# A change to a kernel

A Trainium2 kernel in Tile. Each change is traced through the code before it is run; then its result is given, and at the end why.

## The inputs

From the reference program:

~~~python
D_MODEL = 1024
BATCH = 1
SEQ = 512
DEPTH = 2
N_EVEN = (DEPTH + 1) // 2
N_ODD = DEPTH // 2
GLA_HEADS = 4
GLA_DK = 64
GLA_DV = 128
GLA_GATE_RANK = 16
GLA_GATE_TAU = 16.0
GLA_CHUNK = 64
DSA_HEADS = 4
DSA_HEAD_DIM = 128
IDX_HEADS = 8
IDX_DIM = 64
DSA_TOPK = 256
POOL_WINDOWS = (2, 4, 8, 16)
POOL_GROUPS = 4
POOL_CH = 128
SB_HEADS = 4
SB_HEAD_DIM = 128
BLOCK_Q = 128
ROPE_THETA = 10000.0
NORM_EPS = 1e-6
D_FF = ((8 * D_MODEL + 3 * 256 - 1) // (3 * 256)) * 256
AB_SPLITS = (GLA_HEADS * GLA_DK, GLA_HEADS * GLA_DK, GLA_HEADS * GLA_DV, GLA_GATE_RANK,
             GLA_HEADS * GLA_DV,
             DSA_HEADS * DSA_HEAD_DIM, DSA_HEADS * DSA_HEAD_DIM, DSA_HEADS * DSA_HEAD_DIM,
             IDX_HEADS * IDX_DIM, IDX_DIM, IDX_HEADS)
AB_IN = sum(AB_SPLITS)
D_MIX_AB = GLA_HEADS * GLA_DV + DSA_HEADS * DSA_HEAD_DIM
CD_SPLITS = (POOL_GROUPS * POOL_CH, SB_HEADS * SB_HEAD_DIM, SB_HEADS * SB_HEAD_DIM,
             SB_HEADS * SB_HEAD_DIM)
~~~

The reference program's inputs, by name, type and shape:

~~~text
x: float32 [1, 512, 1024]
c: float32 [1, 1024]
positions: int32 [1, 512]
ada_w: float32 [2, 1024, 6144]
ada_b: float32 [2, 6144]
mix_norm: float32 [2, 1024]
ffn_norm: float32 [2, 1024]
ffn_w1: float32 [2, 1024, 5632]
ffn_w2: float32 [2, 2816, 1024]
ab_w_in: float32 [1, 1024, 3672]
gla_gate_up: float32 [1, 16, 256]
gla_gate_b: float32 [1, 256]
gla_out_norm: float32 [1, 128]
dsa_q_norm: float32 [1, 128]
dsa_k_norm: float32 [1, 128]
ab_w_out: float32 [1, 1024, 1024]
cd_w_in: float32 [1, 1024, 2048]
pool_w: float32 [1, 4, 128, 128]
pool_scale: float32 [1, 512]
sb_q_norm: float32 [1, 128]
sb_k_norm: float32 [1, 128]
cd_w_out: float32 [1, 1024, 1024]
~~~

## The kernel

This version passes the check below. Parts that the changes do not touch are left out, as marked.

~~~python
import math
import numpy as np
import concourse.bass as bass
import concourse.tile as tile
from concourse import mybir
from concourse._compat import with_exitstack
F32 = mybir.dt.float32
F32R = mybir.dt.float32r
BF16 = mybir.dt.bfloat16
I32 = mybir.dt.int32
AF = mybir.ActivationFunctionType
ALU = mybir.AluOpType
PSUM = bass.MemoryType.PSUM
P = 128
T = 512
D = 1024
KD = D // P
NTB = T // P
FF = 2816
# ... lines 20 to 28 left out
def _consts():
    parts = []
    def add(name, a):
        a = np.broadcast_to(np.asarray(a, np.float32), (P, np.asarray(a).shape[-1]))
        KC[name] = (sum(q.shape[1] for q in parts), a.shape[1])
        parts.append(a)
    i = np.arange(P)
    add("ident", np.eye(P))
    add("ones", np.ones((P, P)))
    half = 10000.0 ** (-(np.arange(64) / 64))
    add("frow", half[None, :])
    q = 10000.0 ** (-(np.arange(32) / 32))
    col = q[i % 32] * np.where(i % 64 < 32, -1.0, 1.0)
    add("fcol", col[:, None])
    add("halfpi", np.full((1, 1), math.pi / 2))
    add("addmask", np.where(i[None, :] <= i[:, None], 0.0, NEG))
    add("topmask", np.where(i[None, :] <= i[:, None], 0.0, FLOOR))
    gm = ((i[:, None] <= i[None, :]) & (i[:, None] // 64 == i[None, :] // 64)).astype(np.float32)
    add("gmask", np.concatenate([gm, gm], axis=1))
    add("strict", (i[:, None] < i[None, :]).astype(np.float32))
    add("tri", (i[:, None] >= i[None, :]).astype(np.float32))
    add("sel", np.stack([i < 64, i >= 64], axis=1))
    t = np.arange(16)
    add("icnt", np.concatenate([1.0 / np.minimum(t + 1.0, w) for w in (2, 4, 8, 16)])[None, :])
    return np.ascontiguousarray(np.concatenate(parts, axis=1).astype(np.float32))
_KC = _consts()
# ... lines 55 to 61 stand in the diff
    G = nc.gpsimd
    mm = nc.tensor.matmul
    const = ctx.enter_context(tc.tile_pool(name="const", bufs=1))
    rawp = ctx.enter_context(tc.tile_pool(name="rawp", bufs=2))
    adap = ctx.enter_context(tc.tile_pool(name="adap", bufs=2))
    wp = ctx.enter_context(tc.tile_pool(name="wp", bufs=4))
    hp = ctx.enter_context(tc.tile_pool(name="hp", bufs=4))
    gatep = ctx.enter_context(tc.tile_pool(name="gatep", bufs=1))
    heap = ctx.enter_context(tc.tile_pool(name="heap", bufs=HEAP))
    tiny = ctx.enter_context(tc.tile_pool(name="tiny", bufs=8))
    pp = ctx.enter_context(tc.tile_pool(name="pp", bufs=8, space=PSUM))
    ET = mybir.EngineType
    MANUAL = {ET.PE, ET.Activation, ET.DVE, ET.Pool}
    ctx.enter_context(tc.manual_schedule(engines={ET.PE}))
    uid = [0]
    def nm(s):
        uid[0] += 1
        return f"{s}_{uid[0]}"
    def slot(dt=F32, w=512, name="s"):
        return heap.tile([P, w], dt, tag="s", name=nm(name))
    def bank(name="b"):
        return pp.tile([P, 512], F32, tag="b", name=nm(name))
    def small(w=1, name="t"):
        return tiny.tile([P, w], F32, tag=f"t{w}", name=nm(name))
    def ada_tile():
        return adap.tile([P, 1024], F32, tag="ada", name=nm("ada"))
    def raw_tile():
        return rawp.tile([P, 2048], F32, tag="raw", name=nm("raw"))
    def whl(w=1024):
        return (wp.tile([P, w], F32R, tag="whi", name=nm("whi")),
                wp.tile([P, w], F32R, tag="wlo", name=nm("wlo")))
    lo_eng = [nc.vector]
    def split(hi, lo, src):
        act(hi, src, AF.Copy)
        lo_eng[0].tensor_tensor(lo, src, hi, op=ALU.subtract)
    def mm3(ps, ah, al, bh, bl, first, last):
        mm(ps, ah, bh, start=first, stop=False)
        mm(ps, ah, bl, start=False, stop=False)
        mm(ps, al, bh, start=False, stop=last)
    def mm3_late(ps, ops):
        n = len(ops)
        for i, (ah, al, bh, bl, w_is_a) in enumerate(ops):
            mm(ps, ah, bh, start=i == 0, stop=False)
            mm(ps, *((ah, bl) if w_is_a else (al, bh)), start=False, stop=False)
        for i, (ah, al, bh, bl, w_is_a) in enumerate(ops):
            mm(ps, *((al, bh) if w_is_a else (ah, bl)), start=False, stop=i == n - 1)
# ... lines 108 to 111 left out
    kt = const.tile([P, kc.shape[1]], F32, name="kt")
    K0 = 2 * P + 66
    nc.scalar.dma_start(kt[:, 0:K0], kc[:, 0:K0])
    prmT = const.tile([P, P + 9], F32, name="prmT")
    nc.scalar.dma_start(prmT, prm)
    prm2T = prmT[:, P:P + 9]
    def K(name):
        o, w = KC[name]
        return kt[:, o:o + w]
    ident = K("ident")
    ones = K("ones")
# ... lines 123 to 125 left out
    G.memset(nhalf, -0.5)
    act(cond, craw, AF.Silu)
    condz = const.tile([P, 8, 32], F32, name="condz")
    G.memset(condz, 0.0)
    V.tensor_copy(condz[:, :, 0:1], cond.unsqueeze(2))
    craw2 = const.tile([P, 16], F32, name="craw2")
    for r in (0, 64):
        nc.gpsimd.dma_start(craw2[r:r + 64], c[0].rearrange("(p j) -> p j", j=16))
    act(cond2, craw2, AF.Silu)
    xh = [[None, None] for _ in range(NTB)]
    def load_x(eng):
        for tb in range(NTB):
            for n in range(2):
                xh[tb][n] = slot(name="x")
                eng.dma_start(xh[tb][n], x[0, tb * P:(tb + 1) * P, n * 512:(n + 1) * 512])
# ... lines 141 to 149 stand in the diff
    MAGIC = 12582912.0
    LIM = 3.1415925
    def sincos(ang, sin_out, cos_out, shape3=None):
        w = ang.shape[-1]
        k = slot(w=w, name="rk")
        V.tensor_scalar(k, ang, 1.0 / (2 * math.pi), MAGIC, ALU.mult, ALU.add)
        yield
        V.tensor_scalar(k, k, -MAGIC, None, ALU.add)
        yield
        for cc in (C1, C2, C3):
            V.scalar_tensor_tensor(ang, k, -cc, ang, ALU.mult, ALU.add)
            yield
        V.tensor_scalar(ang, ang, LIM, -LIM, ALU.min, ALU.max)
        act(sin_out, ang, AF.Sin)
        act(k, ang, AF.Abs)
        act(cos_out, k, AF.Sin, bias=K("halfpi"), scale=-1.0)
        yield
    def ada_mm(ps, rows, j0, j1):
        for j in range(j0, j1):
            g = j % 4
            mm(ps[32 * g:32 * g + 32, :], condz[:, j, :], rows[j], start=j < 4, stop=j >= 4)
    def ada_strip(l, s, acc2, lag):
        src = ada_w[l].rearrange("(p j) n -> p j n", j=8)
        for n in range(2):
            acc = slot(name="acc")
            for q in range(2):
                c0 = s * D + n * 512 + q * 256
                rows = []
                for h in range(2):
                    rt = ada_tile().rearrange("p (j n) -> p j n", j=4)
                    tc.keep_in_program_order(nc.sync.dma_start(rt, src[:, 4 * h:4 * h + 4, c0:c0 + 256]))
                    rows += [rt[:, j] for j in range(4)]
                for _ in range(lag):
                    yield
                ps = bank("ad")
                ada_mm(ps[:, 0:256], rows, 0, 8)
                act(acc[:, q * 256:(q + 1) * 256], ps[:, 0:256], AF.Copy)
            acc2.append(acc)
    def ada_cols(l, s, acc2):
        ps = bank("ac")
        for k in range(8):
            mm(ps[:, k:k + 1], acc2[k // 4][:, (k % 4) * P:(k % 4 + 1) * P], ones[:, 0:1],
               start=True, stop=True)
        V.tensor_tensor(adaT[:, l, s * 8:s * 8 + 8], ps[:, 0:8],
                        prmT[:, l * 48 + s * 8:l * 48 + s * 8 + 8], op=ALU.add)
    def ada_amul(l, which):
        V.scalar_tensor_tensor(amul[:, l, which, :], adaT[:, l, 8 + 24 * which:16 + 24 * which], 1.0,
                               prmT[:, 96 + 16 * which + l * 8:104 + 16 * which + l * 8],
                               ALU.add, ALU.mult)
    def ada_mm(ps, rows, j0, j1):
        for j in range(j0, j1):
            g = j % 4
            mm(ps[32 * g:32 * g + 32, :], condz[:, j, :], rows[j], start=j < 4, stop=j >= 4)
    def ada_strip(l, s, acc2, lag):
        src = ada_w[l].rearrange("(p j) n -> p j n", j=8)
        for n in range(2):
            acc = slot(name="acc")
            for q in range(2):
                c0 = s * D + n * 512 + q * 256
                rows = []
                for h in range(2):
                    rt = ada_tile().rearrange("p (j n) -> p j n", j=4)
                    tc.keep_in_program_order(nc.sync.dma_start(rt, src[:, 4 * h:4 * h + 4, c0:c0 + 256]))
                    rows += [rt[:, j] for j in range(4)]
                for _ in range(lag):
                    yield
                ps = bank("ad")
                ada_mm(ps[:, 0:256], rows, 0, 8)
                act(acc[:, q * 256:(q + 1) * 256], ps[:, 0:256], AF.Copy)
            acc2.append(acc)
    def ada_cols(l, s, acc2):
        ps = bank("ac")
        for k in range(8):
            mm(ps[:, k:k + 1], acc2[k // 4][:, (k % 4) * P:(k % 4 + 1) * P], ones[:, 0:1],
               start=True, stop=True)
        V.tensor_tensor(adaT[:, l, s * 8:s * 8 + 8], ps[:, 0:8],
                        prmT[:, l * 48 + s * 8:l * 48 + s * 8 + 8], op=ALU.add)
    def ada_amul(l, which):
        V.scalar_tensor_tensor(amul[:, l, which, :], adaT[:, l, 8 + 24 * which:16 + 24 * which], 1.0,
                               prmT[:, 96 + 16 * which + l * 8:104 + 16 * which + l * 8],
# ... lines 230 to 237 left out
    def ada_vec(l, s, acc2):
        src = ada_w[l].rearrange("(p j) n -> p j n", j=8)
        for n in range(2):
            c0 = s * D + n * 512
            st = {}
            def begin(c0=c0, st=st):
                st["acc"], st["b"] = slot(name="acc"), slot(name="abrow")
                nc.scalar.dma_start(st["b"][0:1], ada_b[l:l + 1, c0:c0 + 512])
            def load(rt, j, c0=c0):
                tc.keep_in_program_order(nc.sync.dma_start(rt, src[:, j, c0:c0 + 512]))
            def end(st=st):
                acc, b = st["acc"], st["b"]
                V.tensor_tensor(acc[0:1], acc[0:1], b[0:1], op=ALU.add)
                hi, lo = slot(F32R, name="acchi"), slot(F32R, name="acclo")
                V.tensor_copy(hi, acc)
                V.tensor_tensor(lo, acc, hi, op=ALU.subtract)
# ... lines 254 to 256 left out
    def ada_pair(l, s0, acc2):
        src = ada_w[l].rearrange("(p j) n -> p j n", j=16)
        for n in range(2):
            st = {}
            def begin(st=st):
                st["acc"] = slot(name="acc")
                acc2.append(st["acc"])
            def load(rt, j, n=n):
                for v in range(2):
                    c0 = (s0 + v) * D + n * 512
                    tc.keep_in_program_order(nc.sync.dma_start(rt[64 * v:64 * v + 64], src[:, j, c0:c0 + 512]))
            for j in range(16):
                yield j, 16, cond2, st, begin, load, lambda: None
    def ada_stream(rows, ahead=8, per=2):
        rows = list(rows)
        tiles = []
        def fetch(i):
            if i < len(rows):
                tiles.append(slot(name="ar"))
                rows[i][5](tiles[i], rows[i][0])
# ... lines 277 to 280 left out
        for i, (j, nj, cnd, st, begin, _, end) in enumerate(rows):
            if j == 0:
                begin()
                V.tensor_scalar(st["acc"], tiles[i], cnd[:, 0:1], None, ALU.mult)
            else:
                V.scalar_tensor_tensor(st["acc"], tiles[i], cnd[:, j:j + 1], st["acc"], ALU.mult, ALU.add)
# ... lines 287 to 291 left out
    def pair_fin(l, s0, acc2):
        ps = bank("ac")
        for k in range(8):
            mm(ps[:, 2 * k:2 * k + 2], acc2[k // 4][:, (k % 4) * P:(k % 4 + 1) * P], K("sel"),
               start=True, stop=True)
        at = slice(s0 * 8, s0 * 8 + 16)
        V.tensor_tensor(adaT[:, l, at].rearrange("p (v k) -> p k v", v=2),
                        ps[:, 0:16].rearrange("p (k v) -> p k v", v=2),
                        prmT[:, l * 48 + s0 * 8:l * 48 + s0 * 8 + 16].rearrange("p (v k) -> p k v", v=2),
# ... lines 301 to 306 left out
    def gate_bcast(acc2):
        g = gatep.tile([P, D], F32, tag="g", name=nm("gate"))
        for n in range(2):
            ps = bank("gb")
            for i in range(2):
                mm(ps, onesr, acc2[n][i], start=i == 0, stop=i == 1)
            act(g[:, n * 512:(n + 1) * 512], ps, AF.Copy)
        return g
    def rstd(dst, src, n, inv):
        G.tensor_scalar(dst, src, inv, EPS, ALU.mult, ALU.add)
        G.tensor_tensor(dst, dst, nhalf[:, 0:n], op=ALU.pow)
    def norm_tb(tb):
        ss = small(2, "ss")
        for n in range(2):
            junk = slot(BF16, name="junk")
            act(junk, xh[tb][n], AF.Square, accum_out=ss[:, n:n + 1])
        r = small(1, "r")
        G.tensor_tensor(r, ss[:, 0:1], ss[:, 1:2], op=ALU.add)
        rstd(r, r, 1, 1.0 / D)
        xn = [slot(name="xn"), slot(name="xn")]
        for n in range(2):
            V.tensor_scalar(xn[n], xh[tb][n], r, None, ALU.mult)
        return xn
    class H:
        pass
    def new_h():
        h = H()
        h.hi = [hp.tile([P, 2, T], F32R, tag="hhi", name=nm("hhi")) for _ in range(4)]
        h.lo = [hp.tile([P, 2, T], F32R, tag="hlo", name=nm("hlo")) for _ in range(4)]
        h.f = {}
        return h
    def h_k(h, l, which, xns, k, t0, hi_act):
        w = P * len(xns)
        tp = bank("tp")
        for i, xn in enumerate(xns):
            nc.tensor.transpose(tp[:, i * P:(i + 1) * P], xn[k // 4][:, (k % 4) * P:(k % 4 + 1) * P], ident)
        if which:
            if k % 2 == 0:
                h.f[k // 2, t0 // 256] = slot(name="hf").rearrange("p (k t) -> p k t", k=2)
            h32 = h.f[k // 2, t0 // 256][:, k % 2]
        else:
            h32 = slot(w=w, name="h32")
        act(h32, tp[:, 0:w], AF.Identity, scale=amul[:, l, which, k:k + 1],
            bias=adaT[:, l, which * 24 + k:which * 24 + k + 1])
        hi = h.hi[k // 2][:, k % 2, t0:t0 + w]
        lo = h.lo[k // 2][:, k % 2, t0:t0 + w]
        if hi_act:
            act(hi, h32, AF.Copy)
        else:
            V.tensor_copy(hi, h32)
        V.tensor_tensor(lo, h32, hi, op=ALU.subtract)
    def hT(h, k, a, b):
        return h.hi[k // 2][:, k % 2, a:b], h.lo[k // 2][:, k % 2, a:b]
    def load_cols(w, c0, n):
        rt = raw_tile()
        r3 = rt[:, 0:8 * n].rearrange("p (k n) -> p k n", k=8)
        nc.sync.dma_start(r3, w.rearrange("(k p) n -> p k n", p=P)[:, :, c0:c0 + n])
        return r3
    def cols_tile(r3, j):
        hi, lo = whl()
# ... lines 367 to 370 left out
    def load_rows(w, k0, nk, c0, n):
        rt = raw_tile()
        r3 = rt[:, 0:nk * n].rearrange("p (k n) -> p k n", k=nk)
        nc.sync.dma_start(r3, w[k0 * P:(k0 + nk) * P, c0:c0 + n].rearrange("(k p) n -> p k n", p=P))
        return r3
    def f1(ps, w3, h, a, b, M=P, late=False):
        if late:
            mm3_late(ps, [(w3[0][:, k, 0:M], w3[1][:, k, 0:M]) + hT(h, k, a, b) + (True,) for k in range(KD)])
            return
        for k in range(KD):
            hh, hl = hT(h, k, a, b)
            mm3(ps, w3[0][:, k, 0:M], w3[1][:, k, 0:M], hh, hl, k == 0, k == KD - 1)
    def f1_pair(w, c0, h):
        r3 = load_cols(w, c0, 256)
        res = []
        for j in range(2):
            w3 = cols_tile(r3, j)
            ps = bank("f1")
# ... lines 389 to 391 left out
    def f2_weights(w, c0):
        ws = []
        for q in range(2):
            r3 = load_rows(w, 4 * q, 4, c0, 512)
            for j in range(2):
                hi, lo = whl()
# ... lines 398 to 401 left out
    def f2_mm(ps, ws, h, tb, k0, k1):
        for k in range(k0, k1):
            hh, hl = hT(h, k, tb * P, (tb + 1) * P)
            hi, lo = ws[k // 2]
            s = slice((k % 2) * 512, (k % 2 + 1) * 512)
            mm3(ps, hh, hl, hi[:, s], lo[:, s], k == 0, k == KD - 1)
    def f2(w, c0, h, done):
        ws = f2_weights(w, c0)
        for half in range(2):
            tbs = (2 * half, 2 * half + 1)
            pss = [bank("f2") for _ in tbs]
# ... lines 413 to 419 left out
    class Pend:
# ... lines 421 to 428 left out
        def over(self, g):
            for _ in g:
# ... lines 431 to 435 left out
        V.tensor_tensor(xh[tb][n], xh[tb][n], tmp, op=ALU.add)
    def out_weights(w, half):
        ws = []
        for q in range(2):
            r3 = load_rows(w, 4 * half + 2 * q, 2, 0, D)
            for j in range(2):
                hi, lo = whl()
# ... lines 443 to 445 left out
    def out_mm(ws, mix, tb, n):
        ps = bank("op")
        for k in range(4):
            s = slice(n * 512, (n + 1) * 512)
# ... lines 450 to 452 left out
    class Mix:
# ... lines 454 to 460 left out
        def at(self, k, tb):
            i, j = (tb, k) if self.by_tb else (k, tb)
            return tuple(q[:, j * P:(j + 1) * P] for q in self.t[i])
    def run(main, *sides, keep=()):
        live = [iter(g) for g in sides]
        for _ in main:
            live = [g for g in live if next(g, "end") != "end"]
            for g in keep:
                next(g, None)
        while live:
            live = [g for g in live if next(g, "end") != "end"]
    def delay(g, n):
        for _ in range(n):
            yield
        yield from g
    def times(g, n):
        g = iter(g)
        while True:
            for _ in range(n):
                if next(g, "end") == "end":
                    return
            yield
    def chain(*gens):
        for g in gens:
            yield from g
    w_ab = ab_w_in[0]
    h0 = new_h()
# ... lines 488 to 581 stand in the diff
    posf = const.tile([P, NTB], F32, name="posf")
    cs = slot(name="cs")
    angk = slot(w=256, name="angk")
    def rot_gen():
        V.tensor_copy(angT, posr)
        yield
        V.tensor_scalar(angT, angT, K("fcol"), None, ALU.mult)
        yield
        yield from sincos(angT, sinT, cosT)
        V.tensor_copy(posf, posi)
        V.tensor_tensor(angk.rearrange("p (t f) -> p t f", f=64),
                        posf.unsqueeze(2).to_broadcast([P, NTB, 64]),
# ... lines 594 to 635 stand in the diff
    sm = slot(name="sm")
    ikr = slot(name="ikr")
    ikh, ikl = slot(F32R, name="ikh"), slot(F32R, name="ikl")
    iqr = []
    iw = const.tile([P, NTB, 8], F32, name="iw")
    gE = []
    gdec = []
    def iq_rope(i):
        t, sq = slot(name="iqr"), slot(name="sw")
        for b in range(2):
            act(sq[b * 32:(b + 1) * 32], acc_ps[i][(b ^ 1) * 32:((b ^ 1) + 1) * 32], AF.Copy)
        for b in range(2, 4):
            o = slice((b ^ 1) * 32, ((b ^ 1) + 1) * 32)
            V.scalar_tensor_tensor(sq[b * 32:(b + 1) * 32], acc_ps[i][o], -1.0, sinT[o], ALU.mult, ALU.mult)
        V.tensor_tensor(sq[0:64], sq[0:64], sinT[0:64], op=ALU.mult)
        V.tensor_tensor(t, acc_ps[i], cosT, op=ALU.mult)
        V.tensor_tensor(t, t, sq, op=ALU.add)
        iqr.append(t)
    iqs = []
    def iq_split(i):
        t = iqr[i]
        for e in range(2):
            a, b = slice(64 * e, 64 * e + 64), slice(64 - 64 * e, 128 - 64 * e)
            s2 = slot(F32R, name="iqs")
            act(s2[a], t[a], AF.Copy)
            V.tensor_tensor(s2[b], t[a], s2[a], op=ALU.subtract)
            iqs.append(s2)
    def small_stuff():
        act(sm[0:112], acc_ps[4][0:112], AF.Copy)
        sw = slot(name="sw")
        act(sw[0:32], acc_ps[4][32:64], AF.Copy)
        V.tensor_copy(sw[32:64], acc_ps[4][0:32])
# ... lines 668 to 673 left out
        iwp = bank("iw")
        for tb in range(NTB):
            nc.tensor.transpose(iwp[:, tb * 8:tb * 8 + 8], sm[64:72, tb * P:(tb + 1) * P], ident[64:72, 64:72])
        V.tensor_scalar(iw.rearrange("p t e -> p (t e)"), iwp[:, 0:32], (8 ** -0.5) * (64 ** -0.5), None, ALU.mult)
        for r in (0, 64):
            act(ikh[r:r + 64], ikr[0:64], AF.Copy)
        for r in (0, 64):
            V.tensor_tensor(ikl[r:r + 64], ikr[0:64], ikh[0:64], op=ALU.subtract)
# ... lines 682 to 688 left out
        for p in range(2):
            pre.append(bank("pre"))
            mm(pre[p], gup[96:112, p * P:(p + 1) * P], sm[96:112, :], start=True, stop=True)
        for p in range(2):
            ga.append(slot(name="ga"))
            act(ga[p], pre[p], AF.Abs, bias=prm2T[:, p:p + 1])
            gm.append(slot(name="gm"))
            V.tensor_scalar(gm[p], pre[p], prm2T[:, p:p + 1], 0.0, ALU.add, ALU.min)
        for p in range(2):
            act(ga[p], ga[p], AF.Exp, scale=-1.0)
        for p in range(2):
            act(ga[p], ga[p], AF.Ln, bias=1.0)
        for p in range(2):
            V.tensor_tensor(gm[p], gm[p], ga[p], op=ALU.subtract)
            gB.append(slot(name="gB"))
            V.tensor_tensor_scan(gB[p], rmask, gm[p], 0.0, ALU.mult, ALU.add)
        for p in range(2):
# ... lines 706 to 708 left out
            V.tensor_tensor(d1[p].rearrange("p (n c) -> p n c", c=64), B3,
                            B3[:, :, 31:32].to_broadcast([P, 8, 64]), op=ALU.subtract)
            V.tensor_tensor(d3[p].rearrange("p (n c) -> p n c", c=64),
                            B3[:, :, 63:64].to_broadcast([P, 8, 64]), B3, op=ALU.subtract)
# ... lines 713 to 715 left out
        for p in range(2):
            e2 = slot(name="ge2")
            dec = const.tile([P, 8], F32, name=nm("gdec"))
            act(e2, d1[p], AF.Exp, scale=-1.0 / 16)
            act(d1[p], d1[p], AF.Exp, scale=1.0 / 16)
            act(d3[p], d3[p], AF.Exp, scale=1.0 / 16)
            act(dec, gB[p].rearrange("p (n c) -> p n c", c=64)[:, :, 63], AF.Exp, scale=1.0 / 16)
            act(gB[p], gB[p], AF.Exp, scale=1.0 / 16)
# ... lines 724 to 731 left out
    def topk():
        for tb in (1, 2, 3):
            n = P * (tb + 1)
            acc = slot(w=n, name="isc")
            for hh in range(8):
                ps = bank("is")
                qs = iqs[hh][:, tb * P:(tb + 1) * P]
                mm(ps[:, 0:n], qs, ikh[:, 0:n], start=True, stop=False)
                mm(ps[:, 0:n], qs, ikl[:, 0:n], start=False, stop=True)
                rl = slot(w=n, name="rl")
                act(rl, ps[:, 0:n], AF.Relu)
                if hh == 0:
                    V.tensor_scalar(acc, rl, iw[:, tb, 0:1], None, ALU.mult)
                else:
                    V.scalar_tensor_tensor(acc, rl, iw[:, tb, hh:hh + 1], acc, ALU.mult, ALU.add)
                if hh % 4 == 3:
                    yield
            V.tensor_tensor(acc[:, tb * P:n], acc[:, tb * P:n], K("topmask"), op=ALU.add)
            iscore.append(acc)
    def select():
        rounds = [(tb, r) for r in range(16) for tb in (3, 2, 1)]
        for i, (tb, r) in enumerate(rounds):
            acc = iscore[tb - 1]
            m8 = small(8, "m8")
            V.max(m8, acc)
            V.match_replace(acc, m8, acc, TAKEN)
            if r == 15:
                V.tensor_scalar(acc, acc, TAKEN_TH, NEG, ALU.is_gt, ALU.mult)
# ... lines 760 to 763 left out
    def in_gla():
        kps = []
        for ps in f1_pair(w_ab, 256, h0):
            t = slot(name="gk")
            act(t, ps, AF.Copy)
            kps.append(t)
            yield
        gq["v"] = [slot(name="gv") for _ in range(NTB)]
        yield from f2(w_ab, 512, h0, lambda tb, ps: act(gq["v"][tb], ps, AF.Copy))
        for p, ps in enumerate(kps):
# ... lines 774 to 778 left out
        for p, ps in enumerate(f1_pair(w_ab, 0, h0)):
# ... lines 780 to 785 left out
        gq["sgr"] = [slot(name="sgr") for _ in range(NTB)]
        yield from f2(w_ab, 1040, h0, lambda tb, ps: act(gq["sgr"][tb], ps, AF.Silu))
    dq = {}
    def rot_tables(norm):
        wr = slot(w=P, name="wr")
        nc.scalar.dma_start(wr, norm[0].partition_broadcast(P))
        Cx, Sx = slot(name="Cx"), slot(name="Sx")
        C4 = Cx.rearrange("p (t j f) -> p t j f", t=NTB, j=2)
        S4 = Sx.rearrange("p (t j f) -> p t j f", t=NTB, j=2)
        cos3 = cs[:, 0:256].rearrange("p (t f) -> p t f", f=64)
        sin3 = cs[:, 256:512].rearrange("p (t f) -> p t f", f=64)
        for j in range(2):
            wj = wr[:, j * 64:(j + 1) * 64].unsqueeze(1).to_broadcast([P, NTB, 64])
            wo = wr[:, (1 - j) * 64:(2 - j) * 64].unsqueeze(1).to_broadcast([P, NTB, 64])
# ... lines 800 to 805 left out
    def head_rstd(raw, dst):
        ss = small(4, "hss")
        for hh in range(4):
            junk = slot(BF16, w=P, name="junk")
            act(junk, raw[:, hh * P:(hh + 1) * P], AF.Square, accum_out=ss[:, hh:hh + 1])
        rstd(dst, ss, 4, 1.0 / P)
    def qk_rope(tabs, is_q, outs, pend):
        Cx, Sx = tabs
        def done(tb, ps):
            rw = slot(name="qraw")
            act(rw, ps, AF.Copy)
            r = small(4, "qr")
# ... lines 818 to 830 left out
            if is_q:
                ns = const.tile([P, 8], F32, name=nm("qsc"))
# ... lines 833 to 835 left out
            else:
                for hh in range(4):
                    act(a3[:, hh], a3[:, hh], AF.Copy, scale=r[:, hh:hh + 1])
            pend.add(lambda: transpose4(a, outs, tb, None))
        return done
    def transpose4(a, outs, tb, scale):
        tp = bank("tp")
        for hh in range(4):
            nc.tensor.transpose(tp[:, hh * P:(hh + 1) * P], a[:, hh * P:(hh + 1) * P], ident)
        kw = {} if scale is None else {"scale": scale}
        if outs[0] == "tb":
            act(outs[1][tb], tp, AF.Copy, **kw)
        else:
            for hh in range(4):
                act(outs[1][hh][:, tb * P:(tb + 1) * P], tp[:, hh * P:(hh + 1) * P], AF.Copy, **kw)
    def in_dsa():
        dq["q"] = [slot(name="dqT") for _ in range(4)]
        dq["k"] = [slot(name="dkT") for _ in range(4)]
        dq["v"] = [slot(name="dv") for _ in range(NTB)]
        pend = Pend(3)
        yield from f2(w_ab, 2064, h0, qk_rope(rot_tables(dsa_k_norm), False, ("head", dq["k"]), pend))
        yield from pend.over(f2(w_ab, 1552, h0, qk_rope(rot_tables(dsa_q_norm), True, ("tb", dq["q"]), pend)))
        yield from pend.over(f2(w_ab, 2576, h0, lambda tb, ps: act(dq["v"][tb], ps, AF.Copy)))
# ... lines 859 to 861 left out
    def gla_state():
# ... lines 863 to 868 left out
        for t2 in range(2):
            tp = bank("tp")
            for i in range(2):
                for p in range(2):
                    tb = 2 * t2 + i
                    nc.tensor.transpose(tp[:, i * 256 + p * P:i * 256 + (p + 1) * P],
# ... lines 875 to 877 left out
        gst.append(slot(name="gst").rearrange("p (c q n) -> p c q n", c=2, q=2))
        for tb in range(NTB):
# ... lines 880 to 905 left out
    def gla_out():
# ... lines 907 to 916 left out
        def sB(tb):
            y = slot(name="gy")
            ss = small(4, "gss")
# ... lines 920 to 937 left out
            for hh in range(4):
                ob = obs[hh % 2][:, hh // 2 * P:(hh // 2 + 1) * P]
                junk = slot(BF16, w=P, name="junk")
# ... lines 941 to 948 left out
        def sC(tb):
            y = ys.pop(tb)
            tp = bank("tp")
# ... lines 952 to 966 left out
    def dsa():
        units = [(tb, hh) for tb in range(NTB) for hh in range(4)]
        stt = {}
        def s1(u):
# ... lines 971 to 976 left out
            V.tensor_tensor_reduce(out=t, in0=lg[:, 0:n], in1=addm[tb][:, 0:n], op0=ALU.add, op1=ALU.max,
                                   scale=1.0, scalar=-3.4e38, accum_out=mx)
# ... lines 979 to 987 left out
        def s2(u):
# ... lines 989 to 991 left out
            tp = bank("tp")
# ... lines 993 to 1020 left out
    for s_ in (2, 3, 4):
# ... lines 1022 to 1037 left out
        ps = bank("gb")
        mm(ps, ones, ada0[2][n], start=True, stop=True)
# ... lines 1040 to 1042 left out
        for tb in range(NTB):
# ... lines 1044 to 1049 left out
    for i, _ in enumerate(ds_):
# ... lines 1051 to 1055 left out
    for _ in ad:
        pass
    for _ in op:
# ... lines 1059 to 1062 left out
        for tb in range(3):
# ... lines 1064 to 1080 left out
        for _ in it:
# ... lines 1082 to 1101 left out
    NP = 4
    NQ = (NF - NP) // 2
    def ffn(l, h, g, side2=(), last=False, nxt=None):
# ... lines 1105 to 1113 left out
        acc = [[None, None] for _ in range(NTB)]
# ... lines 1115 to 1121 left out
        def kt(i):
# ... lines 1123 to 1148 left out
        def t_split(name, src, j, dst=None):
# ... lines 1150 to 1176 left out
        raw = {}
        def q_load(n):
            c0 = (FF if n % 2 else 0) + (NP + n // 2 * 2) * P
# ... lines 1180 to 1189 left out
        def prep(s):
# ... lines 1191 to 1201 left out
            if st == 1:
                prep.y = [slot(name="s2").rearrange("p (k n) -> p k n", k=4) for _ in range(2)]
                for p in range(2):
                    c_ = slice(p * P, (p + 1) * P)
# ... lines 1206 to 1212 left out
            if st in (2, 6):
                for p in range(2):
                    c_ = slice(p * P, (p + 1) * P)
# ... lines 1216 to 1229 left out
        def step_mm(s):
# ... lines 1231 to 1234 left out
            for p in range(2):
                ps = cur[bk][:, p * 256:(p + 1) * 256]
                c_ = slice(p * P, (p + 1) * P)
# ... lines 1238 to 1243 left out
        def keep(name, src, fn=AF.Copy):
# ... lines 1245 to 1249 left out
        def post(s):
            q, st = divmod(s, 7)
            i = NP + 2 * q
            a, b, c_ = cur["a"], cur.get("b"), cur.get("c")
# ... lines 1254 to 1316 left out
        for i in range(NF - NT_ + 2, NF):
            kts.append(kt(i))
# ... lines 1319 to 1321 left out
        for tb in range(NTB):
            for n in range(2):
# ... lines 1324 to 1328 left out
                if tb == 0:
                    y = slot(name="y")
                    act(y, acc[tb][n], AF.Copy)
                    acc[tb][n] = y
# ... lines 1333 to 1335 left out
                for m in range(2) if tb == 0 else (n,):
                    residual(tb, m, acc[tb][m], g)
                    if last:
                        nc.sync.dma_start(out[0, tb * P:(tb + 1) * P, m * 512:(m + 1) * 512], xh[tb][m])
            if tb < 2 and not last:
                xa.append(norm_tb(tb))
# ... lines 1342 to 1344 left out
    h1 = boundary(out_weights(ab_w_out[0], 1), mixB, g, 0, 1, ffn_first(0))
    ada1 = {s_: [] for s_ in range(2, 6)}
    ada0[5], adap0 = [], []
    side0 = ada_stream(chain(ada_vec(0, 5, ada0[5]), ada_pair(1, 0, adap0), ada_vec(1, 2, ada1[2])))
    def cd_first(h):
        ws = f2_weights(cd_w_in[0], 512)
        pss = [bank("f2") for _ in range(NTB)]
        ops = [[hT(h, k, tb * P, (tb + 1) * P)
                + tuple(q[:, (k % 2) * 512:(k % 2 + 1) * 512] for q in ws[k // 2]) + (False,)
                for k in range(KD)] for tb in range(2)]
        for kk in range(4):
            for tb in range(2):
                for k in (2 * kk, 2 * kk + 1):
                    hh, hl, whi, wlo, _ = ops[tb][k]
                    mm(pss[tb], hh, whi, start=k == 0, stop=False)
                    mm(pss[tb], hl, whi, start=False, stop=False)
            if kk % 2:
                yield
        for kk in range(4):
            for tb in range(2):
                for k in (2 * kk, 2 * kk + 1):
                    hh, hl, whi, wlo, _ = ops[tb][k]
                    mm(pss[tb], hh, wlo, start=False, stop=k == KD - 1)
            if kk % 2:
                yield
        for tb in range(2, 4):
# ... lines 1371 to 1378 left out
    w_cd = cd_w_in[0]
    sb = {}
    def transpose_split(a, outs, tb, sc):
        tp = bank("tp")
        for hh in range(4):
            nc.tensor.transpose(tp[:, hh * P:(hh + 1) * P], a[:, hh * P:(hh + 1) * P], ident)
        if outs[0] == "tb":
            dst = [(outs[1][tb][0], outs[1][tb][1], tp)]
        else:
            dst = [tuple(t[:, tb * P:(tb + 1) * P] for t in outs[1][hh]) + (tp[:, hh * P:(hh + 1) * P],)
                   for hh in range(4)]
        for hi, lo, src in dst:
            act(hi, src, AF.Copy, scale=sc)
        for hi, lo, src in dst:
            V.scalar_tensor_tensor(lo, src, sc, hi, ALU.mult, ALU.subtract)
    def sb_norm(outs, scale_col, extra, pend):
        sc = const.tile([P, 1], F32, name=nm("sbsc"))
        V.tensor_scalar(sc, prm2T[:, scale_col:scale_col + 1], extra, None, ALU.mult)
        def done(tb, ps):
            rw = slot(name="sraw")
            act(rw, ps, AF.Copy)
            r = small(4, "sr")
# ... lines 1401 to 1405 left out
    def in_cd():
        sb["q"] = [(slot(F32R, name="sqhi"), slot(F32R, name="sqlo")) for _ in range(4)]
        sb["k"] = [(slot(F32R, name="skhi"), slot(F32R, name="sklo")) for _ in range(4)]
        pend = Pend(3)
        qd = sb_norm(("head", sb["q"]), 7, 1.0, pend)
        for tb in range(NTB):
# ... lines 1412 to 1414 left out
        sb["v"] = [slot(name="sv") for _ in range(NTB)]
        yield from pend.over(f2(w_cd, 1536, h2, lambda tb, ps: act(sb["v"][tb], ps, AF.Copy)))
# ... lines 1417 to 1430 left out
    def sbatt():
        zz = {}
        def stA(hh):
# ... lines 1434 to 1436 left out
            for u, js in enumerate(UN):
                z = bank("z")
# ... lines 1439 to 1444 left out
            for u, w in enumerate(UW):
# ... lines 1446 to 1449 left out
            for u in range(3):
                act(sa[u], sa[u], AF.Exp, scale=-1.0)
            for u in range(3):
                act(sa[u], sa[u], AF.Ln, bias=1.0)
# ... lines 1454 to 1460 left out
            for u in range(3):
                act(hi[u], sa[u], AF.Copy)
            for u in range(3):
                V.tensor_tensor(lo[u], sa[u], hi[u], op=ALU.subtract)
            zz[hh] = (zs, hi, lo)
        def stB(hh):
            zs, hi, lo = zz[hh]
            pss = []
            for u, js in enumerate(UN):
                ps = bank("sn")
                for j, o in js[::-1]:
# ... lines 1472 to 1478 left out
                    for i, (lt, r, c0) in enumerate(ops):
                        mm(ps[:, c0:o + n], lt, r, start=i == 0, stop=i == len(ops) - 1)
                pss.append(ps)
            for u, w in enumerate(UW):
                V.tensor_tensor(zs[u], zs[u], pss[u][:, 0:w], op=ALU.subtract)
# ... lines 1484 to 1489 left out
        def stC(hh):
            zs, _, _ = zz.pop(hh)
            o = bank("so")
            for j in range(4):
                u, c0 = where[j]
                mm(o[:, j * P:T], sb["v"][j][:, hh * P:(hh + 1) * P], zs[u][:, c0:c0 + T - j * P],
                   start=j == 0, stop=j == 3)
            hi, lo = mixD.put(hh)
            act(hi, o, AF.Copy)
            V.tensor_tensor(lo, o, hi, op=ALU.subtract)
# ... lines 1500 to 1503 left out
    def pool_mix(pend):
        pw = slot(name="pw")
        nc.scalar.dma_start(pw.rearrange("p (g d) -> p g d", g=4), pool_w[0].rearrange("g c d -> c g d"))
        gi = 0
        for c0 in (0, 256):
            for ps in f1_pair(w_cd, c0, h2):
                u = slot(name="pu")
                act(u, ps, AF.Copy)
                s = u
                sft = 1
                for _ in range(gi + 1):
# ... lines 1515 to 1521 left out
                V.scalar_tensor_tensor(po, s, 1.0 / w, u, ALU.mult, ALU.subtract)
                t16 = small(16, "t16")
                V.tensor_tensor(t16, s[:, 0:16], K("icnt")[:, gi * 16:gi * 16 + 16], op=ALU.mult)
                V.tensor_tensor(po[:, 0:16], t16, u[:, 0:16], op=ALU.subtract)
# ... lines 1526 to 1528 left out
    def pool_out(gi, po, pw):
        ps = bank("py")
        mm(ps, pw[:, gi * P:(gi + 1) * P], po, start=True, stop=True)
        sc = prm2T[:, 3 + gi:4 + gi]
        hi, lo = mixC.put(gi)
        act(hi, ps, AF.Copy, scale=sc)
        V.scalar_tensor_tensor(lo, ps, sc, hi, ALU.mult, ALU.subtract)
# ... lines 1536 to 1540 left out
    def l1_main():
        yield from in_cd()
        yield from outproj_first(cd_w_out[0], 0, mixC, gl["g1"])
    lo_eng[0] = nc.gpsimd
    ad = chain(*(ada_strip(1, s_, ada1[s_], 1) for s_ in (3, 4)))
    run(l1_main(), fin1(), delay(sbatt(), 6), keep=(ad,))
    for _ in ad:
        pass
    for s_ in (3, 4):
        ada_fin(1, s_, ada1[s_])
    lo_eng[0] = nc.vector
    h3 = boundary(out_weights(cd_w_out[0], 1), mixD, gl["g1"], 1, 1, ffn_first(1))
    ffn(1, h3, lambda: gate_bcast(ada1[5]), ada_stream(ada_vec(1, 5, ada1[5])), last=True)
_INS = ["x", "c", "positions", "ada_w", "ada_b", "ffn_w1", "ffn_w2", "ab_w_in", "gla_gate_up",
        "dsa_q_norm", "dsa_k_norm", "ab_w_out", "cd_w_in", "pool_w", "cd_w_out"]
_PRM = ["ada_b", "mix_norm", "ffn_norm", "gla_gate_b", "gla_out_norm", "pool_scale", "sb_q_norm", "sb_k_norm"]
def _arrays(inputs):
# ... lines 1558 to 1564 stand in the diff
    import concourse.bacc as _bacc
    from concourse.bass_utils import run_bass_kernel_spmd
    nc = _bacc.Bacc("TRN2", target_bir_lowering=False, num_devices=1)
    arrays, aps = {}, []
    for name, a in _arrays(inputs).items():
        arrays[f"in_{name}_dram"] = a
        aps.append(nc.dram_tensor(f"in_{name}_dram", a.shape, mybir.dt.from_np(a.dtype),
                                  kind="ExternalInput").ap())
    out = nc.dram_tensor("out_0_dram", (1, T, D), F32, kind="ExternalOutput").ap()
    with tile.TileContext(nc) as tc:
        trunk(tc, *aps, out)
    r = run_bass_kernel_spmd(nc, [arrays], core_ids=[0])
    return r.results[0]["out_0_dram"]
~~~

## The check

Each version is built for the chip and then run in the instruction-level simulator with its race detector on. The run must end, and the outputs must be finite and agree with the reference within bounds. A version can fail by a data race, a semaphore race, a deadlock, NaN or inf, wrong values, a read of memory that it has not written, or a refusal by the build. The simulator fills memory that was never written with NaN and refuses most reads of bytes that still belong to an earlier tile. Tile gives a tile its slot at its first write; tiles of one tag take their slots in the order in which the code first writes them, while other ready work may be reordered; a deadlock over slots is found when the kernel is built. The race detector takes semaphore waits and drains, with what follows from them, as order. Queue order serves between TensorE's matmuls and transposes, except in the row-tile case below; on another engine it does not order a compute instruction's write after an earlier compute instruction's read, whatever the distance. It also counts as data races, when nothing orders them, two engines on one PSUM bank and 32-partition quadrant, reads included; two matmuls from different row tiles of one tiling mode into one bank and quadrant; and two Pool instructions in which different Q7 cores both read or both write the same 16 partitions, the cores being counted from each operand's start partition. A wait on an engine's compute instruction covers its earlier compute instructions. Most reads of SBUF or PSUM bytes last written under another tensor's name are refused, padding included.

## Change 1, to the kernel above

~~~diff
--- before.py
+++ after.py
@@ -55,7 +55,7 @@
 _KA = ("ident", "ones", "addmask", "topmask", "gmask", "strict", "tri")
 @with_exitstack
 def trunk(ctx, tc, x, c, positions, ada_w, ada_b, ffn_w1, ffn_w2, ab_w_in, gla_gate_up,
-          dsa_q_norm, dsa_k_norm, ab_w_out, cd_w_in, pool_w, cd_w_out, prm, w0, kc, out):
+          dsa_q_norm, dsa_k_norm, ab_w_out, cd_w_in, pool_w, cd_w_out, prm, w0a, w0b, kc, out):
     nc = tc.nc
     act = nc.scalar.activation
     V = nc.vector
@@ -141,9 +141,6 @@
     posi = const.tile([P, NTB], I32, name="posi")
     posr = slot(I32, name="posr")
     gup = const.tile([P, 256], F32, name="gup")
-    nc.scalar.dma_start(posi, positions[0].rearrange("(t p) -> p t", p=P))
-    nc.scalar.dma_start(posr, positions[0].partition_broadcast(P))
-    nc.scalar.dma_start(gup[96:112], gla_gate_up[0])
     adaT = const.tile([P, 2, 48], F32, name="adaT")
     amul = const.tile([P, 2, 2, 8], F32, name="amul")
     C1, C2, C3 = 6.25, 17.0 / 512.0, -1.7817820414e-5
@@ -488,94 +485,110 @@
     man = tc.manual_schedule(engines=MANUAL | {ET.SP})
     man.__enter__()
     rows = {}
-    ws0 = [None] * KD
-    def st_ada(s_, n):
-        src = ada_w[0].rearrange("(p j) n -> p j n", j=8)
-        c0 = s_ * D + n * 512
-        rows[s_, n] = []
-        for q in range(2):
-            if n == 0 or (s_, q) == (0, 1):
-                for j in range(4 * q, 4 * q + 4):
-                    r_ = slot(name="ar")
-                    nc.sync.dma_start(r_, src[:, j, c0:c0 + 512])
-                    rows[s_, n].append(r_)
-            else:
-                w = 4 if s_ else 2
-                for j in range(4 * q, 4 * q + 4, w):
-                    t = (raw_tile() if s_ else ada_tile()).rearrange("p (j n) -> p j n", j=w)
-                    nc.sync.dma_start(t, src[:, j:j + w, c0:c0 + 512])
-                    rows[s_, n] += [t[:, i] for i in range(w)]
+    src0 = ada_w[0].rearrange("(p j) n -> p j n", j=8)
+    def st_ada(s_, c_, tiles):
+        c0 = s_ * D + c_ * 256
+        w = 8 // len(tiles)
+        rows[s_, c_] = []
+        for i, t in enumerate(tiles):
+            t = t.rearrange("p (j n) -> p j n", j=w)
+            nc.sync.dma_start(t, src0[:, i * w:(i + 1) * w, c0:c0 + 256])
+            rows[s_, c_] += [t[:, j] for j in range(w)]
+    def slots4():
+        return [slot(name="ar") for _ in range(4)]
+    wa = [None] * KD
     def st_w(k):
-        wt = slot(name="w0a"), slot(w=112, name="w0b")
-        nc.sync.dma_start(wt[0], w0[k * P:(k + 1) * P, 0:512])
-        nc.sync.dma_start(wt[1], w0[k * P:(k + 1) * P, 512:624])
-        ws0[k] = wt
-    load_x(nc.sync)
-    st_ada(1, 0)
-    st_ada(0, 0)
-    for k in range(4):
-        st_w(k)
-    st_ada(1, 1)
-    st_ada(0, 1)
-    for k in range(4, 8):
-        st_w(k)
-    nc.sync.dma_start(kt[:, K0:], kc[:, K0:])
+        wa[k] = slot(name="w0a")
+        nc.sync.dma_start(wa[k], w0a[k * P:(k + 1) * P])
+    x0 = []
+    for tb in range(NTB):
+        x0.append(wp.tile([P, D], F32, tag=("whi", "wlo")[tb % 2], name=nm("x0")))
+        nc.sync.dma_start(x0[tb], x[0, tb * P:(tb + 1) * P])
+    wb = gatep.tile([P, D], F32, tag="g", name=nm("w0b"))
+    def st_load(c_):
+        for s_ in (1, 0):
+            st_ada(s_, c_, slots4() if c_ == 3 or (c_, s_) == (1, 0) else
+                   [ada_tile() for _ in range(2)] if c_ == 1 else [raw_tile()])
+        if c_ == 0:
+            nc.sync.dma_start(wb[:, 0:896], w0b)
+        for k in (2 * c_, 2 * c_ + 1):
+            st_w(k)
+        if c_ == 1:
+            nc.sync.dma_start(posi, positions[0].rearrange("(t p) -> p t", p=P))
+            nc.sync.dma_start(posr, positions[0].partition_broadcast(P))
+            nc.sync.dma_start(gup[96:112], gla_gate_up[0])
+        if c_ == 3:
+            nc.sync.dma_start(kt[:, K0:], kc[:, K0:])
+    st_load(0)
+    st_load(1)
     wbank = bank("wm")
     def warm(n):
         for _ in range(n):
             mm(wbank, idle[:, 0:P], idle, start=True, stop=True)
-    def st_row(s_, n):
+    def st_strips(c_):
         ps = bank("ad")
-        ada_mm(ps, rows[s_, n], 0, 8)
+        for i, s_ in enumerate((1, 0)):
+            ada_mm(ps[:, i * 256:(i + 1) * 256], rows[s_, c_], 0, 8)
         acc = slot(name="acc")
         act(acc, ps, AF.Copy)
         return acc
-    def st_cols(n, accs):
+    def st_cols(c_, acc):
         ps = bank("adac")
-        for k in range(4):
-            for s_ in range(2):
-                mm(ps[:, s_ * 4 + k:s_ * 4 + k + 1], accs[s_][:, k * P:(k + 1) * P], ones[:, 0:1],
-                   start=True, stop=True)
-        ks = slice(4 * n, 4 * n + 4)
-        V.tensor_tensor(adaT[:, 0, 0:16].rearrange("p (s k) -> p s k", s=2)[:, :, ks],
-                        ps[:, 0:8].rearrange("p (s k) -> p s k", s=2),
-                        prmT[:, 0:16].rearrange("p (s k) -> p s k", s=2)[:, :, ks], op=ALU.add)
-        V.scalar_tensor_tensor(amul[:, 0, 0, ks], adaT[:, 0, 8 + 4 * n:12 + 4 * n], 1.0,
-                               prmT[:, 96 + 4 * n:100 + 4 * n], ALU.add, ALU.mult)
+        for i in range(4):
+            mm(ps[:, i:i + 1], acc[:, i * P:(i + 1) * P], ones[:, 0:1], start=True, stop=True)
+        ks = slice(2 * c_, 2 * c_ + 2)
+        for i, s_ in enumerate((1, 0)):
+            o = slice(8 * s_ + 2 * c_, 8 * s_ + 2 * c_ + 2)
+            V.tensor_tensor(adaT[:, 0, o], ps[:, 2 * i:2 * i + 2], prmT[:, o], op=ALU.add)
+        V.scalar_tensor_tensor(amul[:, 0, 0, ks], adaT[:, 0, 8 + 2 * c_:10 + 2 * c_], 1.0,
+                               prmT[:, 96 + 2 * c_:98 + 2 * c_], ALU.add, ALU.mult)
+    def st_norm(tb):
+        ss, r = small(1, "ss"), small(1, "r")
+        act(slot(BF16, w=D, name="junk"), x0[tb], AF.Square, accum_out=ss)
+        rstd(r, ss, 1, 1.0 / D)
+        xn = [slot(name="xn"), slot(name="xn")]
+        for n in range(2):
+            V.tensor_scalar(xn[n], x0[tb][:, n * 512:(n + 1) * 512], r, None, ALU.mult)
+        return xn
     def st_tp1(tp, k, tb):
         nc.tensor.transpose(tp[:, tb * P:(tb + 1) * P], xn0[tb][k // 4][:, (k % 4) * P:(k % 4 + 1) * P], ident)
     def st_tp(k):
-        tp = bank("tp")
+        tps[k] = bank("tp")
         for tb in range(NTB):
-            st_tp1(tp, k, tb)
-        return tp
-    def st_h(k, tp):
+            st_tp1(tps[k], k, tb)
+    def st_h(k):
         h32 = slot(name="h32")
-        act(h32, tp, AF.Identity, scale=amul[:, 0, 0, k:k + 1], bias=adaT[:, 0, k:k + 1])
+        act(h32, tps[k], AF.Identity, scale=amul[:, 0, 0, k:k + 1], bias=adaT[:, 0, k:k + 1])
         hh, hl = hT(h0, k, 0, T)
         V.tensor_copy(hh, h32)
         V.tensor_tensor(hl, h32, hh, op=ALU.subtract)
+    wsp = {}
+    def st_wb_split():
+        hi, lo = whl()
+        act(hi[:, 0:896], wb[:, 0:896], AF.Copy)
+        V.tensor_tensor(lo[:, 0:896], wb[:, 0:896], hi[:, 0:896], op=ALU.subtract)
+        wsp["b"] = hi, lo
     def st_w_split(k):
-        wa, wb = ws0[k]
-        whi, wlo = whl()
-        act(whi[:, 0:512], wa, AF.Copy)
-        act(whi[:, 512:624], wb, AF.Copy)
-        V.tensor_tensor(wlo[:, 0:512], wa, whi[:, 0:512], op=ALU.subtract)
-        V.tensor_tensor(wlo[:, 512:624], wb, whi[:, 512:624], op=ALU.subtract)
-        return whi, wlo
+        if k % 2 == 0:
+            wsp["a"] = whl()
+        hi, lo = (q[:, (k % 2) * 512:(k % 2 + 1) * 512] for q in wsp["a"])
+        act(hi, wa[k], AF.Copy)
+        V.tensor_tensor(lo, wa[k], hi, op=ALU.subtract)
+        wsp[k] = hi, lo
     acc_ps = []
-    def st_mm(k, w):
-        whi, wlo = w
+    def st_mm(k):
         if not acc_ps:
             acc_ps.extend(bank("ko") for _ in range(5))
         hh, hl = hT(h0, k, 0, T)
-        tiles = [(acc_ps[i][0:112 if i == 4 else P], slice(i * P, 624 if i == 4 else (i + 1) * P))
-                 for i in (4, 0, 1, 2, 3)]
-        for ps, c in tiles:
-            mm(ps, whi[:, c], hh, start=k == 0, stop=False)
-            mm(ps, wlo[:, c], hh, start=False, stop=False)
-        for ps, c in tiles:
-            mm(ps, whi[:, c], hl, start=False, stop=k == KD - 1)
+        tiles = [(acc_ps[i], tuple(q[:, i * P:(i + 1) * P] for q in wsp[k])) for i in range(4)]
+        tiles.append((acc_ps[4][0:112], tuple(q[:, k * 112:(k + 1) * 112] for q in wsp["b"])))
+        for ps, (wh, _) in tiles:
+            mm(ps, wh, hh, start=k == 0, stop=False)
+        yield
+        for ps, (_, wl) in tiles:
+            mm(ps, wl, hh, start=False, stop=False)
+        for ps, (wh, _) in tiles:
+            mm(ps, wh, hl, start=False, stop=k == KD - 1)
     cosT = slot(name="cosT")
     sinT = slot(name="sinT")
     angT = slot(name="angT")
@@ -594,42 +607,47 @@
                         K("frow").unsqueeze(1).to_broadcast([P, NTB, 64]), op=ALU.mult)
         yield
         yield from sincos(angk, cs[:, 256:512], cs[:, 0:256])
-    warm(16)
-    xn0 = [norm_tb(tb) for tb in range(NTB)]
-    tps = [bank("tp") for _ in range(4)]
+    tps = {}
+    xn0 = [st_norm(tb) for tb in range(NTB)]
+    warm(14)
+    for k in range(4):
+        tps[k] = bank("tp")
     for tb in range(NTB):
         for k in range(4):
             st_tp1(tps[k], k, tb)
-    for _ in rot_gen():
+        warm(2)
+    acc = st_strips(0)
+    st_load(2)
+    st_load(3)
+    st_wb_split()
+    st_w_split(0)
+    st_w_split(1)
+    st_cols(0, acc)
+    warm(8)
+    st_h(0)
+    st_h(1)
+    rot = rot_gen()
+    for k in range(KD):
+        c_ = (k + 1) // 2
+        if k in (2, 4):
+            next(rot, None)
+            next(rot, None)
+        if k % 2 and c_ < 4:
+            acc = st_strips(c_)
+        for _ in st_mm(k):
+            if k % 2 and c_ < 4:
+                st_cols(c_, acc)
+                st_h(2 * c_)
+                st_w_split(2 * c_)
+                st_h(2 * c_ + 1)
+                st_w_split(2 * c_ + 1)
+        if k % 2 == 0 and 0 < k < 6:
+            st_tp(k + 2)
+            st_tp(k + 3)
+        for _ in range(2):
+            next(rot, None)
+    for _ in rot:
         pass
-    warm(6)
-    a1 = st_row(1, 0)
-    a0 = st_row(0, 0)
-    wsp = {0: st_w_split(0), 1: st_w_split(1)}
-    st_cols(0, (a0, a1))
-    warm(10)
-    for k in range(4):
-        st_h(k, tps[k])
-    for k in range(4):
-        wsp[k + 2] = st_w_split(k + 2) if k < 2 else None
-        if k == 3:
-            a1 = st_row(1, 1)
-            a0 = st_row(0, 1)
-        st_mm(k, wsp[k])
-    tps += [st_tp(4)]
-    st_cols(1, (a0, a1))
-    tps += [st_tp(5)]
-    wsp[4] = st_w_split(4)
-    st_h(4, tps[4])
-    wsp[5] = st_w_split(5)
-    for k in range(4, 8):
-        if k + 2 < 8:
-            tps.append(st_tp(k + 2))
-        if k + 1 < 8:
-            st_h(k + 1, tps[k + 1])
-        st_mm(k, wsp[k])
-        if k + 2 < 8:
-            wsp[k + 2] = st_w_split(k + 2)
     man.__exit__(None, None, None)
     onesr = const.tile([P, P], F32R, name="onesr")
     V.tensor_copy(onesr, ones)
@@ -1558,7 +1576,9 @@
     a = {n: np.ascontiguousarray(inputs[n]) for n in _INS}
     a["prm"] = np.ascontiguousarray(np.concatenate([inputs[n].reshape(-1, P) for n in _PRM]).T)
     w = inputs["ab_w_in"][0]
-    a["w0"] = np.ascontiguousarray(np.concatenate([w[:, 3088:3672], w[:, 1000:1040]], axis=1))
+    w0 = np.concatenate([w[:, 3088:3672], w[:, 1000:1040]], axis=1)
+    a["w0a"] = np.ascontiguousarray(w0[:, :512])
+    a["w0b"] = np.ascontiguousarray(w0[:, 512:].reshape(KD, P, 112).transpose(1, 0, 2).reshape(P, KD * 112))
     a["kc"] = _KC
     return a
 def kernel(**inputs):
~~~

### Trace

1. The diff, hunk by hunk.
- Signature and `_arrays`: `w0` becomes `w0a` [1024, 512] and `w0b` [128, 896].
- The DMAs of `posi`, `posr`, `gup` move from the scalar queue into `st_load(1)` on sync.
- Loads: `st_ada` fetches 256-column strips into raw, ada or heap tiles. `load_x(nc.sync)` is removed. `x0` takes tags "whi"/"wlo" of `wp`, and `wb` takes tag "g" of `gatep`.
- New `st_strips`, `st_norm`, `st_wb_split`; `st_cols` and `st_w_split` are rewritten; `st_mm` becomes a generator. PSUM tag "b", 8 banks.
- The driver is reordered under the manual schedule of PE, ACT, DVE, Pool, SP.

2. Host layout. `w0` has 584 + 40 = 624 columns, so `w0[:, 512:]` has 112. After reshape and transpose, `w0b[p, k*112+j] = w0[k*128+p, 512+j]`, which `q[:, k * 112:(k + 1) * 112]` selects. The dictionary order `prm, w0a, w0b, kc` matches the signature.

3. Strips. A raw tile with w=8 gives n=256, two ada tiles with w=4 give 256, four slots with w=2 give 256. All match `c0:c0 + 256`.
- In `st_strips`, i=0 (s=1) writes columns 0:256 and finishes j=0..7 before i=1 starts. The Trainium skill, PSUM — Partial Sum Buffer, says a first matmul clears bits, not data, so the finished half survives.
- `st_cols`: columns 0,1 hold s=1, columns 2,3 hold s=0, for k = 2c, 2c+1. `o = 8*s_+2*c_` agrees, and `amul` reads `8+2c`, written just above it.

4. Does `wp` (4 slots per tag) deadlock? Order of first writes on "whi": x0[0], x0[2], wb pair, pairs for k=0, 2, 4, 6; "wlo" is alike with x0[1], x0[3].
- The k=2 pair is fifth and needs an x0 slot, released after `st_norm`.
- The k=4 pair takes the other x0 slot.
- The k=6 pair is written inside `st_mm(5)` and needs the k=0 pair, finished in `st_mm(1)`. No cycle forms.
- Each x0 is 4096 bytes per partition, the size of a `whl()` tile.

5. Raw pool, 2 slots. `st_load(0)` takes both. `st_load(2)` needs them back, and `st_strips(0)` is traced before it. Its inputs came from earlier SP loads, so SP's wait ends. The two ada tiles of c=1 fill `adap` exactly. `HEAP` is left out, so heap pressure from `slots4()` cannot be counted.

6. Does PSUM deadlock? Live tiles by hand:
- `wbank` is first written at `warm(14)` and lives to `warm(8)`. With tps0-3 that is 5; "ad" makes 6 until its ACT copy; "adac" 6 or 7.
- k=0: `acc_ps` needs 5. tps2, tps3 hold 2; wbank, adac, tps0, tps1 are freed by steps traced earlier. Total 7.
- k=1: "ad" is the eighth. "adac" waits for the copy of "ad", already traced. `st_h(2)`, `st_h(3)` free tps2, tps3.
- k=2: tps4, tps5 make 7. k=3 repeats k=1. k=4: tps6, tps7 make 7. k=5 repeats again.
The count never passes 8.

7. Accumulation. Each `acc_ps[i]` has its own bank, `start=k == 0` on the first matmul, `stop` on the last at k=7. `h0` slice k is written by `st_h` before `st_mm(k)`: 0,1 up front, 2,3 in k=1, 4,5 in k=3, 6,7 in k=5. `st_h(2)` writes `h.hi[1]`, which `st_mm(1)` does not read. `wsp[k]` follows the same pattern.

8. Rotary inputs. `posr` and `posi` are loaded in `st_load(1)`, before the first `next(rot)` after k=0. `frow`, `fcol`, `halfpi` end at 256+64+1+1 = 322 = `K0`, covered by the early DMA. `gup` is read after the manual block.

9. `st_norm`. The junk tile is BF16 × 1024 = 2048 bytes, one slot. `ss` and `r` both use tag t1: 8 tiles in 8 slots. The sum covers all 1024 columns with `1.0 / D`, which is right.

10. `wb` on tag "g", one slot. It is read only on 0:896, which the DMA wrote, and is released after `st_wb_split`, before any later gate.

11. Who fills `xh` now? It starts as `xh = [[None, None] for _ in range(NTB)]`. The printed writer is `load_x`, with `xh[tb][n] = slot(name="x")`. The removed `load_x(nc.sync)` is the only printed call, and the diff adds none. `x0` is not stored in `xh`, and its slots are handed to weight pairs in step 4.
- The reader is `V.tensor_tensor(xh[tb][n], xh[tb][n], tmp, op=ALU.add)` in `residual`. With None there, tracing stops with an error at the build.
- Does the passing code fill `xh` a second time? `load_x(eng)` takes an engine argument, which one call site would not need. Layer 0's mixing is heavy on heap slots, and the first `xh` is read only by the start-up `norm_tb` until the first residual. A second call that rebinds `xh` before that residual fits both facts.
- The new code also drops x into borrowed `wp` slots that it overwrites by k=5, which only works if such a reload exists.
- Lines 1022 to 1101, where the first residual is driven, are left out. The printed lines neither show a second call nor exclude one, so this step stays open.

12. New operand forms. x0 and wb are F32 under shared tags; ACT and DVE read them from SBUF. `act(hi, wa[k], AF.Copy)` and the subtract write F32R slices of 512 columns. `V.tensor_tensor(adaT…, ps[:, 2i:2i+2], prmT…)` has one PSUM input. Both DVE reads of "adac" are on one engine. `warm(2)` writes only `wbank`; `idle` is defined in lines left out.

13. Cross-engine PSUM. "ad" is read by ACT only, after all 16 matmuls. `tps[k]` is read by ACT only, after its four transposes. The sharing of banks passes through tile release, so no two engines meet on one bank.

14. Weighing. Slots, banks, indices and first writes all close on printed lines. The riskiest new access is the eighth PSUM bank at odd k, closed by `act(acc, ps, AF.Copy)` freeing "ad" before "adac". Two points remain open: the fill of `xh` (a build error if no other call exists) and heap pressure under the manual SP order (a deadlock at build). Neither is shown by a printed line. The forecast is a pass, with a build refusal as the main risk.

Verdict before the run: it passes the check (chance of passing: 62 in 100).

### Result

The version passed the check. It also gave the right result on a Trainium2 chip.

## Why change 1 passed

A near version deadlocked:

~~~text
DeadlockException: Deadlock detected!
Tile raw_27_156 (needed by I-157, InstDMACopy from kernel.py::495) is waiting for a slot of tag 'raw' of pool 'rawp' (bufs=2); all of that tag's slots are held by raw_15_128, raw_16_130.
If the tiles on a line above must be live at the same time, raise bufs= for their tag or give some of them another tag.
  line 1589, in kernel: with tile.TileContext(nc) as tc:
~~~

From that version to this one:

~~~diff
--- before.py
+++ after.py
@@ -506,5 +506,5 @@
         nc.sync.dma_start(x0[tb], x[0, tb * P:(tb + 1) * P])
     wb = gatep.tile([P, D], F32, tag="g", name=nm("w0b"))
-    for c_ in range(4):
+    def st_load(c_):
         for s_ in (1, 0):
             st_ada(s_, c_, slots4() if c_ == 3 or (c_, s_) == (1, 0) else
@@ -518,5 +518,8 @@
             nc.sync.dma_start(posr, positions[0].partition_broadcast(P))
             nc.sync.dma_start(gup[96:112], gla_gate_up[0])
-    nc.sync.dma_start(kt[:, K0:], kc[:, K0:])
+        if c_ == 3:
+            nc.sync.dma_start(kt[:, K0:], kc[:, K0:])
+    st_load(0)
+    st_load(1)
     wbank = bank("wm")
     def warm(n):
@@ -615,4 +618,6 @@
         warm(2)
     acc = st_strips(0)
+    st_load(2)
+    st_load(3)
     st_wb_split()
     st_w_split(0)
~~~

The tightest place is `rawp` (bufs=2). `c_`=0 and `c_`=2 each take two `raw_tile()`s, so the third raw load needs a slot that only the matmuls of `st_strips(0)` release. The order `acc = st_strips(0)`, then `st_load(2)`, keeps it right.

The near version traced all four rounds up front. The message shows `raw_27_156`, likely the first strip of `c_`=2, waiting on `raw_15_128` and `raw_16_130`, likely those of `c_`=0.

The message does not print the cycle. The likely one follows from the check's rule that tiles of one tag are first written in code order, plus the code's manual schedule:
- SP stalls at the third raw load.
- `st_w(4)`, `st_w(5)` and `slots4()` sit behind it and write heap tag "s".
- The `xn` tiles of `st_norm` share that tag and were traced later, so they wait.
- The `st_tp1` transposes need `xn0` and precede `st_strips(0)` on PE, so the raw slots never free.

The passing version has the same `raw_tile()` calls, but `st_norm`, the transposes for `k` 0 to 3, the 16 strip matmuls and `acc` are all traced before `st_load(2)`, and none depends on it. The message's remedy, raising `bufs`, was not run.

The trace in hindsight. Step 14 overstates when it says that slots "all close on printed lines": step 5 could not count the heap's, and step 14 itself leaves heap pressure open. Step 5 decided it: `st_strips(0)` is traced before `st_load(2)`. It checked only the strip inputs and did not follow the heap tag's write order, the likely closer of the near version's cycle. Step 14 ranked the eighth PSUM bank as the riskiest access; the near run points at `rawp`.

Step 11 rested on left-out lines and a guess at a second `load_x` call. The pass settles that `xh` is filled before `residual`, though not where. It also settles the heap pressure left open in steps 5 and 14, where `HEAP` was not printed. Step 12 left `idle` to omitted lines.

To carry over. When loads are hoisted under a manual schedule, count each tag's tiles against `bufs`. For the first load that must wait, check that the releasing reader needs nothing behind it on that queue, including tiles of a shared tag that the code writes later.
